# A change to a kernel

A Trainium2 kernel in Tile. Each change is traced through the code before it is run; then its result is given, and at the end why.

## The inputs

From the reference program:

~~~python
D_MODEL = 1024
BATCH = 1
SEQ = 512
DEPTH = 1
HEAD_DIM = 64
D_MIX = D_MODEL
D_MIX_A = D_MIX // 2
D_MIX_B = D_MIX - D_MIX_A
N_HEADS_A = D_MIX_A // HEAD_DIM
DIFF_QK_DIM = HEAD_DIM // 2
N_HEADS_B = D_MIX_B // HEAD_DIM
GQA_GROUP = 4
N_KV_B = N_HEADS_B // GQA_GROUP
D_FF = ((8 * D_MODEL // 3 + 127) // 128) * 128
GRID_W = 64
ROPE_THETA = 10000.0
ROPE_AXIS_DIM = HEAD_DIM // 2
N_BUCKETS = 32
MAX_DISTANCE = 128
Q_BLOCK = 128
EPS = 1e-6
COLS_QA = N_HEADS_A * 2 * DIFF_QK_DIM
COLS_KA = N_HEADS_A * 2 * DIFF_QK_DIM
COLS_VA = N_HEADS_A * HEAD_DIM
COLS_QB = N_HEADS_B * HEAD_DIM
COLS_KB = N_KV_B * HEAD_DIM
COLS_VB = N_KV_B * HEAD_DIM
D_IN_PROJ = COLS_QA + COLS_KA + COLS_VA + COLS_QB + COLS_KB + COLS_VB
_first_inputs = first_inputs
_narrow_inputs = first_inputs
CTX_LEN = 256
RET_W = D_MODEL // 2
RET_HEADS = 4
RET_HEAD_DIM = RET_W // RET_HEADS
RET_CHUNK = 128
ROPE_BASE = 10000.0
ROPE_FREQS = RET_HEAD_DIM // 4
FNET_W = D_MODEL // 4
N_BRANCH = 3
def setup_inputs(seed=0):
    out = dict(first_inputs(seed))
    for name, value in second_inputs(seed + 1).items():
        if name != "x":
            out[name + "_2"] = value
    for name, value in third_inputs(seed + 2).items():
        if name != "x":
            out[name + "_3"] = value
    return out
def setup_inputs(seed=0):
    import zlib
    import numpy as np
    out = dict(_drawn_inputs(seed))
    spreads = {}
    factors = {'c_2': 8.0,
     'ctx_2': 8.0,
     'c_ctx_2': 8.0,
     'w_mod_2': 8.0,
     'b_mod_2': 8.0,
     'g_pre_mix_2': 8.0,
     'g_post_mix_2': 8.0,
     'g_pre_mlp_2': 8.0,
     'g_post_mlp_2': 8.0,
     'w_in_2': 8.0,
     'ret_decay_logit_2': 8.0,
     'sgu_w_s_2': 8.0,
     'sgu_b_s_2': 8.0,
     'sgu_norm_2': 8.0,
     'w_branch_a_2': 8.0,
     'w_branch_b_2': 8.0,
     'w_branch_c_2': 8.0,
     'w_out_2': 8.0,
     'w_up_2': 8.0,
     'w_down_2': 8.0,
     'norm_mix_3': 8.0,
     'short_conv_b_3': 64.0,
     'q_norm_3': 8.0,
     'kv_norm_3': 8.0,
     'qk_norm_q_3': 8.0,
     'qk_norm_k_3': 8.0,
     'filt_b3_3': 4.82,
     'hyena_bias_3': 8.0,
     'out_norm_attn_3': 35.385,
     'out_norm_hyena_3': 39.966,
     'norm_ffn_3': 3.982,
     'ffn_conv_b_3': 4.069,
     'w_ple_gate_3': 2.898,
     'ple_norm_3': 64.0}
    for name, (base, spread) in spreads.items():
        noise = np.random.default_rng([zlib.crc32(name.encode()), seed]).standard_normal(out[name].shape)
        drawn = base * np.exp(spread * noise) if base else spread * noise
        out[name] = __import__('jax').numpy.asarray(drawn.astype(out[name].dtype))
    for name, factor in factors.items():
        out[name] = (out[name] * factor).astype(out[name].dtype)
    return out
~~~

## The kernel

This version passes the check below. Parts that the changes do not touch are left out, as marked.

~~~python
import math
from contextlib import ExitStack, contextmanager
import numpy as np
import concourse.bass as bass
import concourse.tile as tile
from concourse import mybir
F32 = mybir.dt.float32
F32R = mybir.dt.float32r
I32 = mybir.dt.int32
AF = mybir.ActivationFunctionType
ALU = mybir.AluOpType
AX = mybir.AxisListType
# ... lines 13 to 23 left out
class K:
# ... lines 25 to 40 left out
    BANKS = {"mm": "abcdef", "scores": "ab", "scores3": "ab", "abh": "abh", "e": "e", "fh": "fh", "turned": "cd", "out": "ef", "pj": "h", "cdef": "cdef", "st": "g", "bg": "h", "abcd": "abcd", "ef": "ef"}
    def __init__(self, ctx, tc, D):
# ... lines 43 to 45 left out
        self.const = E(tc.tile_pool(name="const", bufs=1))
# ... lines 47 to 52 left out
        self.ident = self.const.tile([128, 128], F32, name="ident")
        nc.sync.dma_start(out=self.ident, in_=D["ident"])
# ... lines 55 to 60 left out
    def t(self, name, dt=F32):
        if name in self.SECOND:
            return self.ph.tile([128, 512], dt, name=name, tag="v", bufs=3)
        return self.tp.tile([128, 512], dt, name=name, tag="u", bufs=self.NU)
# ... lines 65 to 73 left out
    def phase(self, name, side=None):
        old = getattr(self, "ph", None)
        with self.tc.tile_pool(name=name, bufs=1, side=side, reuse_waits="tile") as p:
            self.ph = p
            yield
            self.ph = old
    def psum(self, kind="mm"):
        ring = self.BANKS[kind]
        tag = ring[self.turn.get(kind, 0) % len(ring)]
        self.turn[kind] = self.turn.get(kind, 0) + 1
        return self.ps.tile([128, 512], F32, name=tag, tag=tag, bufs=1)
    def mm3(self, out, pairs):
        self.mm3x(out, pairs, True, True)
    def mm3x(self, out, pairs, first, last):
        n = len(pairs)
        for i, (ah, al, bh, bl) in enumerate(pairs):
            mm = self.nc.tensor.matmul
            mm(out, ah, bh, start=(first and i == 0), stop=False)
            mm(out, ah, bl, start=False, stop=False)
            self.last_mm = mm(out, al, bh, start=False, stop=(last and i == n - 1)).ins
    def weight(self, src, n, nk, own=0):
        nc = self.nc
        pool = self.ph if own else self.wp
        raw = self.ahead.pop(0) if self.ahead else self.raw(src, n)
# ... lines 98 to 109 left out
    def weight_halves(self, src, own):
        nc = self.nc
        raw = self.raw(src, 1024)
# ... lines 113 to 120 left out
    def weight_tiles(self, src, own):
        nc = self.nc
        raw = self.raw(src, 1024)
# ... lines 124 to 130 left out
    def raw(self, src, n):
        r = self.wp.tile([128, 1024], F32, name="wraw", tag="wraw", bufs=self.NW)
        self.nc.sync.dma_start(out=r[:, :n], in_=src)
        return r
    def weight_bg(self, src, eng):
        nc = self.nc
        raw = self.ph.tile([128, 512], F32, name="bwr", tag="bwr", bufs=3)
        nc.sync.dma_start(out=raw, in_=src)
# ... lines 139 to 143 left out
    def split_act(self, x, name, bufs, scale=None):
        nc = self.nc
        pool = self.xp if name == "x" else self.ph
        hi = self.keep(name + "h", bufs, F32R, pool, tag=name)
        lo = self.keep(name + "l", bufs, F32R, pool, tag=name)
        if scale is None:
            nc.scalar.activation(hi, x, AF.Copy)
            nc.vector.tensor_sub(lo, x, f32v(hi))
        else:
            self.last_hi = nc.scalar.activation(hi, x, AF.Copy, scale=scale).ins
            nc.vector.scalar_tensor_tensor(out=lo, in0=x, scalar=scale, in1=f32v(hi), op0=ALU.mult, op1=ALU.subtract)
        return hi, lo
    def rsqrt(self, p, w, scale, eps=EPS, own=False):
        nc = self.nc
        m, y, u, r = ((self.ph if own else self.tp).tile([128, 4 if own else 64], F32, name=n, tag="rs4" if n != "rr" else "rsr", bufs=4 if n != "rr" else 6) for n in ("rm", "ry", "ru", "rr"))
        m, y, u, r = (t[:, :w] for t in (m, y, u, r))
        if eps is EPS:
            nc.vector.tensor_scalar(out=m, in0=p, scalar1=scale, scalar2=EPS, op0=ALU.mult, op1=ALU.add)
        else:
            nc.vector.scalar_tensor_tensor(out=m, in0=p, scalar=scale, in1=eps, op0=ALU.mult, op1=ALU.add)
        nc.scalar.activation(y, m.bitcast(I32), AF.Exp, scale=-0.5 * LN2 / 2 ** 23, bias=self.rs_bias)
        for c, o in ((1.50017, y), (1.5, r)):
            nc.vector.tensor_mul(u, y, y)
            nc.vector.scalar_tensor_tensor(out=u, in0=u, scalar=-0.5, in1=m, op0=ALU.mult, op1=ALU.mult)
            self.last_rs = nc.vector.scalar_tensor_tensor(out=o, in0=u, scalar=c, in1=y, op0=ALU.add, op1=ALU.mult).ins
        return r
    def tok_sums(self, st, s, ind, n, nq=4):
        s = s if isinstance(s, list) else [s]
        for q in range(nq):
            for i, a in enumerate(s):
                self.nc.tensor.matmul(st[:, q * n:q * n + n], a[:, q * 128:q * 128 + 128], ind[:, :n], start=(i == 0), stop=(i == len(s) - 1))
    def rows(self, r, kind="mm"):
        p = self.psum(kind)
        for q in range(4):
            self.last_row = self.nc.tensor.transpose(p[:, q * 128:q * 128 + 128], r[:, q:q + 1].to_broadcast([128, 128]), self.ident).ins
        return p
    def head_rows(self, r, split, kind="mm"):
        nc = self.nc
        n = r.shape[2]
        if n == 2 and not split:
            p = self.psum(kind)
            for q in range(4):
                for h in range(2):
                    nc.tensor.matmul(p[h * 64:h * 64 + 64, q * 128:q * 128 + 128], r[:, q, h:h + 1].to_broadcast([128, 64]), self.ident, start=True, stop=True)
            return p
        e = self.t("hr").rearrange("p (q w) -> p q w", q=4)
        if split:
            for i in range(2):
                nc.gpsimd.tensor_copy(e[:, :, i * 64:i * 64 + 64].rearrange("p q (h d) -> p q h d", h=2), r.unsqueeze(3).to_broadcast([128, 4, 2, 32]))
        else:
            nc.gpsimd.tensor_copy(e.rearrange("p q (h d) -> p q h d", h=n), r.unsqueeze(3).to_broadcast([128, 4, n, 128 // n]))
        p = self.psum(kind)
        for q in range(4):
            nc.tensor.transpose(p[:, q * 128:q * 128 + 128], e[:, q], self.ident)
        return p
    def rstd(self, acc, dim=1024, kind="st", own=False):
        st = self.psum(kind)
        self.tok_sums(st, acc, self.ones, 1)
        return self.rsqrt(st[:, :4], 4, 1.0 / dim, own=own)
    def on_rows(self, r, kind="mm"):
        rb = self.keep("rb", 2, pool=self.xp)
        self.nc.scalar.activation(rb, self.rows(r, kind), AF.Copy)
        return rb
    def sumsq(self, sqs):
        acc = sqs[0]
        for s in sqs[1:]:
            acc = self.acc_sq(acc, s, 1)
        return acc
    def feed_start(self, g):
        self.fg, self.facc, self.fx = g, None, []
        self.fres = self.dr.tile([8, 128, 512], F32, name="resid", tag="resid", bufs=2)
    def feeder(self, g):
        self.feed_start(g)
        return lambda c, x: self.feed(x)
    def feed(self, x):
        nc = self.nc
        c = len(self.fx)
        self.fx.append(self.split_act(x, "x", 16, self.fg[:, c:c + 1]))
        nc.sync.dma_start(out=self.fres[c], in_=x)
        self.facc = self.acc_sq(self.facc, self.sq(x), c)
    def feed_end(self):
        r = self.rstd(self.facc)
        return self.fx, (self.on_rows(r), r), self.fres
    def load_x(self, res, c):
        x = self.ld("xo")
        self.nc.sync.dma_start(out=x, in_=res[c])
        return x
    def sq(self, x):
        s = self.t("sq")
        self.last_sq = self.nc.scalar.activation(s, x, AF.Square).ins
        return s
# ... lines 235 to 249 left out
    def start(self, g):
        nc, xs = self.nc, []
        self.ahead = [self.wp.tile([128, 1024], F32, name="wraw", tag="wraw", bufs=self.NW) for _ in range(2)]
        self.first = 2
        x = self.D["x"]
        for a in range(0, 1024, 512):
            for r, n in zip(self.ahead, ("ffn1_w_gate", "ffn1_w_up")):
                nc.sync.dma_start(out=r[:, a:a + 512], in_=self.D[n][0][:, a:a + 512])
                for _ in range(2 if a else 1):
# ... lines 259 to 265 left out
        xhl = [self.split_act(x, "x", 16, g[:, c:c + 1]) for c, x in enumerate(xs)]
        acc, last_hi = None, self.last_hi
        for c, x in enumerate(xs):
            with self.tc.issue_after(last_hi):
                s = self.sq(x)
# ... lines 271 to 275 left out
        xhl, (rb, rtok), xs = inp
# ... lines 277 to 316 left out
    def bias_rows(self):
        nc = self.nc
        tb = self.ph.tile([32, 8], F32, name="tb")
        nc.sync.dma_start(out=tb, in_=self.D["rel_bias"])
        d1 = self.dr.tile([8, 1024], F32, name="be1")
        d2 = self.dr.tile([128, 8, 1024], F32, name="be2")
        for i in range(2):
            oh = self.ld("oh")
            nc.sync.dma_start(out=oh[:32], in_=self.D["onehot"][:, i * 512:(i + 1) * 512])
            p = self.psum()
            nc.tensor.matmul(p[:8], tb, oh[:32], start=True, stop=True)
            e = self.t("be")
            nc.vector.tensor_scalar(out=e[:8], in0=p[:8], scalar1=-1.0, scalar2=None, op0=ALU.mult)
            nc.sync.dma_start(out=d1[:, i * 512:(i + 1) * 512], in_=e[:8])
        nc.sync.dma_start(out=d2, in_=d1.unsqueeze(0).to_broadcast([128, 8, 1024]))
        return d2
    def neg_lam(self):
        nc = self.nc
        w = self.ph.tile([128, 4, 32], F32, name="lamv")
        nc.sync.dma_start(out=w, in_=self.D["lambda"].to_broadcast([128, 128]))
        pr = self.ph.tile([128, 2, 32], F32, name="lamp")
        nc.vector.tensor_mul(pr[:, 0], w[:, 0], w[:, 1])
        nc.vector.tensor_mul(pr[:, 1], w[:, 2], w[:, 3])
        s = self.ph.tile([128, 2], F32, name="lams")
        nc.vector.reduce_sum(s, pr, axis=AX.X)
        e = self.ph.tile([128, 2], F32, name="lame")
        nc.scalar.activation(e, s, AF.Exp)
        d = self.ph.tile([128, 1], F32, name="lamd")
        nc.vector.tensor_sub(d, e[:, 1:2], e[:, 0:1])
        r = self.ph.tile([128, 1], F32, name="lamr")
        nc.vector.tensor_scalar(out=r, in0=d, scalar1=-(0.8 - 0.6 * math.exp(-0.0)), scalar2=None, op0=ALU.add)
        return r
    def proj(self, src, xhl, nk=8, kind="mm", own=0):
        W = self.weight(src, nk * 128, nk, own)
        p = self.psum(kind)
        self.mm3(p, [W[k] + xhl[k] for k in range(nk)])
        return p
    def attend(self, heads, fill=None, lag=0):
        n, pvs, fin, self.marks = len(heads), [], None, []
        for step in range(4 * n + 4 + lag):
            f, (h, q) = None, divmod(step, 4)
            if h < n:
                unit, vt, odd, dst, done = heads[h]
                if q == 0:
                    pvs.append([None, [], vt, odd, dst, done])
                f = unit(q)
            if fin:
                fin[0].append(fin[1]())
            fin = (pvs[h][1], f) if f else None
            h, kc = divmod(step - 4 - lag, 4)
            if h >= 0:
                pv = pvs[h]
                self.values(pv, kc)
                if kc == 3:
                    self.fold(pv[0], pv[3], pv[4])
                    if pv[5]:
                        pv[5]()
            if fill:
                with self.tc.issue_after(self.marks[-1] if self.marks else self.last_score):
                    next(fill, None)
    def values(self, pv, kc):
        nc = self.nc
        if kc == 0:
            pv[0] = self.psum(self.out)
        o, ps_, vt = pv[:3]
        pt = self.psum("turned")
        for q in range(4):
            nc.tensor.transpose(pt[:, q * 128:(q + 1) * 128], ps_[q][:, kc * 128:(kc + 1) * 128], self.ident)
        if kc in self.PLAIN:
            w = f32v(self.keep("pth", 4, F32R, tag="pt"))
            nc.scalar.activation(w, pt, AF.Copy)
            self.marks.append(nc.tensor.matmul(o, f32v(vt[kc]), w, start=(kc == 0), stop=(kc == 3)).ins)
            return
        hi = self.keep("pth", 4, F32R, tag="pt")
        lo = self.keep("ptl", 4, F32R, tag="pt")
        nc.scalar.activation(hi, pt, AF.Copy)
        nc.vector.tensor_sub(lo, pt, f32v(hi))
        nc.tensor.matmul(o, vt[kc], hi, start=(kc == 0), stop=False)
        self.marks.append(nc.tensor.matmul(o, vt[kc], lo, start=False, stop=(kc == 3)).ins)
    def fold(self, o, odd, dst):
        nc = self.nc
        a, b = (slice(64, 128), slice(0, 64)) if odd else (slice(0, 64), slice(64, 128))
        c = self.t("fold")
        nc.scalar.activation(c[a], o[b], AF.Copy)
        nc.vector.tensor_add(dst[a], o[a], c[a])
    def soft(self, p, mx, sm, e):
        self.nc.scalar.activation(e, p, AF.Exp, scale=-1.0, bias=mx, accum_out=sm)
        return e
    def parts(self, f, name, scale=None):
        nc = self.nc
        hl = self.keep("hl", self.HL, F32R, w=1024).rearrange("p (a w) -> p a w", a=2)
        if scale is None:
            nc.scalar.activation(hl[:, 0], f, AF.Copy)
            nc.vector.tensor_sub(hl[:, 1], f, f32v(hl[:, 0]))
        else:
            nc.scalar.activation(hl[:, 0], f, AF.Copy, scale=scale)
            nc.vector.scalar_tensor_tensor(out=hl[:, 1], in0=f, scalar=scale, in1=f32v(hl[:, 0]), op0=ALU.mult, op1=ALU.subtract)
        d = self.dr.tile([128, 2, 512], F32, name=name, tag=name, bufs=4)
        nc.sync.dma_start(out=d, in_=f32v(hl))
        return d
    def part_rows(self, d, part, row, dims):
        return bass.AP(tensor=d.tensor, offset=d.offset + row * 1024 + part * 512, ap=[[s * 1024, n] for s, n in dims] + [[1, 512]])
    def proj_pieces(self, src, xhl, evac, kind="pj"):
        W = self.weight(src, 1024, 8)
        p = self.psum(kind)
        for k in range(0, 8, 2):
            self.mm3x(p, [W[k] + xhl[k], W[k + 1] + xhl[k + 1]], k == 0, k == 6)
            if k == 6:
                evac(p)
            yield
    def mix1(self, inp, gnext):
        nc, D = self.nc, self.D
        xhl, (rb, rtok), res = inp
        outer = self.ph
        gs = self.ph.tile([128, 1], F32, name="subln")
        nc.vector.tensor_scalar(out=gs, in0=self.vec("diff_subln"), scalar1=1.0 - (0.8 - 0.6 * math.exp(-0.0)), scalar2=None, op0=ALU.mult)
        gq, ind = self.vec("qk_norm1"), self.vec("ind1")
        ocs = [self.keep("oc", 8) for _ in range(8)]
        with self.phase("att"):
            part = self.dr.tile([8, 128, 512], F32, name="part")
            self.heads1(xhl, rb, gq, ind, ocs, lambda: self.half_res(ocs, gs, res, part))
        with self.phase("wo"):
            ohl = self.o_parts(ocs, gs, (6, 2, 7, 3))
            self.feed_start(gnext)
            for c in range(8):
                xo = self.load_x(part, c)
                p = self.proj(D["w_out"][c][:, 512:], ohl, 4)
                xn = self.keep("xn", 8)
                nc.vector.tensor_add(xn, p, xo)
                self.feed(xn)
            return self.feed_end()
    def o_parts(self, ocs, gs, cs, name="o", bufs=8):
        o = {c: self.split_act(ocs[c], name, bufs, gs if c < 4 else None) for c in cs}
        return [o[c] for c in sorted(cs)]
    def half_res(self, ocs, gs, res, part):
        nc, D = self.nc, self.D
        ohl = self.o_parts(ocs, gs, (0, 4, 1, 5), "x", 16)
        for c in range(8):
            x = self.keep("xa", 3)
            nc.sync.dma_start(out=x, in_=res[c])
            W = self.weight(D["w_out"][c][:, :512], 512, 4)
            p = self.psum("pj")
            for k in range(0, 4, 2):
                self.mm3x(p, [W[k] + ohl[k], W[k + 1] + ohl[k + 1]], k == 0, k == 2)
                if k == 2:
                    nc.vector.tensor_add(x, p, x)
                    nc.sync.dma_start(out=part[c], in_=x)
                yield
    def heads1(self, xhl, rb, gq, ind, ocs, rest):
        nc, D = self.nc, self.D
        nlam, brows = self.nlam, self.brows
        cs = self.keep("rope", 1, w=1024).rearrange("p (a w) -> p a w", a=2)
        nc.sync.dma_start(out=cs, in_=D["rope1"])
        def rope(p, c):
            i = int(c == 4)
            f0 = self.t("rf0")
            nc.vector.tensor_mul(f0, p, rb)
            st = self.psum("st")
            self.tok_sums(st, self.sq(f0), ind, 2)
            rr = self.rsqrt(st[:, :8], 8, 1.0 / 64)
            a = self.t("ra")
            nc.vector.scalar_tensor_tensor(out=a, in0=f0, scalar=gq[:, i:i + 1], in1=cs[:, 0], op0=ALU.mult, op1=ALU.mult)
            rot = self.t("rot")
            for x, y in ((slice(0, 64), slice(64, 128)), (slice(64, 128), slice(0, 64))):
                nc.scalar.activation(rot[x], f0[y], AF.Copy, scale=gq[y, i:i + 1])
            nc.gpsimd.tensor_mul(rot, rot, cs[:, 1])
            nc.gpsimd.tensor_add(rot, a, rot)
            p = self.head_rows(rr.rearrange("p (q h) -> p q h", q=4), True, "st")
            f = self.t("rf")
            nc.vector.scalar_tensor_tensor(out=f, in0=p, scalar=1.0 if c == 4 else -0.125, in1=rot, op0=ALU.mult, op1=ALU.mult)
            gds[c] = self.parts(f, "kpd" if c == 4 else "qpd")
        def keys(kv):
            ds = []
            for i in range(2):
                t = self.keep("kg", 3, F32R)
                for r in range(2):
                    for a in range(2):
                        nc.sync.dma_start(out=f32v(t[64 * r + 32 * a:64 * r + 32 * a + 32]), in_=self.part_rows(gds[4], i, 32 * kv + 64 * a, [(1, 32)]))
                ds.append(t)
            return ds
        vt = [self.keep("vt", 5, F32R, w=1024).rearrange("p (q h d) -> p q h d", q=4, h=2) for _ in range(5)]
        def turn_v(p, c):
            f = self.t("vf")
            nc.vector.tensor_mul(f, p, rb)
            p = self.psum("st")
            for q in range(4):
                nc.tensor.transpose(p[:, q * 128:q * 128 + 128], f[:, q * 128:q * 128 + 128], self.ident)
            p = p.rearrange("p (q h d) -> p q h d", q=4, h=2)
            nc.scalar.activation(vt[c][:, :, :, 0:64], p, AF.Copy)
            nc.vector.tensor_sub(vt[c][:, :, :, 64:128], p, f32v(vt[c][:, :, :, 0:64]))
        def scaled(ds, c, tag, p, scale):
            f = self.t("af")
            nc.vector.scalar_tensor_tensor(out=f, in0=p, scalar=scale, in1=rb, op0=ALU.mult, op1=ALU.mult)
            ds[c] = self.parts(f, tag)
        def operand(tag, d, r, order):
            t = self.keep(tag, 4, F32R, tag="op1", w=1024).rearrange("p (r w) -> p r w", r=2)
            for b, o in enumerate(order):
                nc.sync.dma_start(out=f32v(t[32 * b:32 * b + 32]), in_=self.part_rows(d, o, 64 * r, [(1, 32), (32, 2)]))
            return t
        def diff_head(h, sms, q2, k2):
            r = h % 2
            bt = self.keep("btab", 2, w=896)
            nc.sync.dma_start(out=bt, in_=bass.AP(tensor=brows.tensor, offset=brows.offset + 127 + 1024 * h, ap=[[8 * 1024 - 1, 128], [1, 896]]))
            def unit(q):
                mx = self.small("mx", 2, 4)
                es = []
                for s in range(2):
                    p = self.psum("scores")
                    self.last_score = nc.tensor.matmul(p, q2[:96, s, q * 128:(q + 1) * 128], k2[:96, s], start=True, stop=True).ins
                    e0 = self.ld("e0") if s == 0 else self.keep("e1", 12)
                    nc.vector.tensor_tensor_reduce(out=e0, in0=p, in1=bt[:, 384 - 128 * q:896 - 128 * q], scale=1.0, scalar=0.0, op0=ALU.add, op1=ALU.min, accum_out=mx[:, s:s + 1])
                    es.append(self.soft(e0, mx[:, s:s + 1], sms[:, s, q, r:r + 1], e0))
                def weights():
                    rs = self.small("rs", 1, 4)
                    nc.vector.reciprocal(rs, sms[:, 1, q, r:r + 1])
                    nc.vector.scalar_tensor_tensor(out=rs, in0=rs, scalar=nlam, in1=sms[:, 0, q, r:r + 1], op0=ALU.mult, op1=ALU.mult)
                    if q in self.PQ:
                        nc.gpsimd.tensor_scalar(out=es[1], in0=es[1], scalar1=rs, scalar2=None, op0=ALU.mult)
                        nc.gpsimd.tensor_add(es[1], es[1], es[0])
                    else:
                        nc.vector.scalar_tensor_tensor(out=es[1], in0=es[1], scalar=rs, in1=es[0], op0=ALU.mult, op1=ALU.add)
                    return es[1]
                return weights
            return unit
        def gqa_head(r, sms, qt, kt):
            def unit(q):
                mx = self.small("mx", 2, 4)
                p = self.psum("scores")
                for i in range(2):
                    nc.tensor.matmul(p, qt[:, q * 128:(q + 1) * 128], kt[i], start=(i == 0), stop=(i == 1))
                nc.vector.tensor_reduce(out=mx[:, 0:1], in_=p, op=ALU.min, axis=AX.X)
                e = self.soft(p, mx[:, 0:1], sms[:, 0, q, r:r + 1], self.keep("e1", 12))
                return lambda: e
            return unit
        qds, kds, gds, ops = {}, {}, {}, {}
        def lazy(mk):
            box = []
            def unit(q):
                if not box:
                    box.append(mk())
                return box[0](q)
            return unit
        def chunk(kind, c):
            return {"q": (D["w1_in"][c], lambda p: scaled(qds, c, "qdd", p, -(32 ** -0.5))),
                    "k": (D["w1_in"][4 + c], lambda p: scaled(kds, c, "kdd", p, 1.0)),
                    "g": (D["w1_in"][8 + c], lambda p: rope(p, c)),
                    "v": (D["w1_v"][c], lambda p: turn_v(p, c))}[kind]
        def ahead_diff(c, r):
            ops[c, r] = operand("qd", qds[c], r, (0, 0, 1)), operand("kd", kds[c], r, (0, 1, 0))
        def ahead_gqa(c, r):
            if r == 0 and c % 2 == 0:
                kg[c // 2] = keys(c // 2)
            t = self.keep("qg", 2, F32R)
            for i in range(2):
                for a in range(2):
                    nc.sync.dma_start(out=f32v(t[64 * i + 32 * a:64 * i + 32 * a + 32]), in_=self.part_rows(gds[c], i, 32 * r + 64 * a, [(1, 32)]))
            ops[4 + c, r] = t
        def mk_diff(c, r):
            ahead_gqa(c, r)
            return diff_head(2 * c + r, sms[c], *ops[c, r])
        def mk_gqa(c, r):
            if (c, r) != (3, 1):
                ahead_diff(c + r, 1 - r)
            return gqa_head(r, sms[4 + c], ops[4 + c, r], kg[c // 2])
        kg = {}
        sms = [self.ph.tile([128, 2 if c < 4 else 1, 4, 2], F32, name=f"sums{c}") for c in range(8)]
        def normed(c):
            def done():
                ri = self.small("ri", 8)
                nc.vector.reciprocal(ri, sms[c][:, 0].rearrange("p q h -> p (q h)"))
                if c < 4:
                    st = self.psum("st")
                    self.tok_sums(st, self.sq(ocs[c]), ind[:, 2:4], 2)
                    m = self.small("rim", 8)
                    nc.vector.tensor_mul(m, ri, ri)
                    nc.vector.scalar_tensor_tensor(out=m, in0=st[:, :8], scalar=1.0 / 64, in1=m, op0=ALU.mult, op1=ALU.mult)
                    r = self.rsqrt(m, 8, 1.0)
                    nc.vector.tensor_mul(ri, ri, r)
                nc.vector.tensor_mul(ocs[c], ocs[c], self.head_rows(ri.rearrange("p (q h) -> p q h", q=4), False, "st"))
            return done
        for kind, c in (("q", 0), ("k", 0), ("g", 0), ("g", 4), ("v", 0), ("v", 4)):
            src, evac = chunk(kind, c)
            evac(self.proj(src, xhl))
            if kind == "k":
                ahead_diff(0, 0)
        def fill():
            self.pool_lo = True
            for c in range(1, 4):
                for kind in "gqkv":
                    yield from self.proj_pieces(*chunk(kind, c)[:1], xhl, chunk(kind, c)[1])
            yield from rest()
            self.pool_lo = False
        heads = []
        for c in range(4):
            for r in range(2):
                h = 2 * c + r
                heads.append((lazy(lambda c=c, r=r: mk_diff(c, r)), [vt[c][:, q, r] for q in range(4)], r, ocs[c], normed(c) if r else None))
                heads.append((lazy(lambda c=c, r=r: mk_gqa(c, r)), [vt[4][:, q, h // 4] for q in range(4)], r, ocs[4 + c], normed(4 + c) if r else None))
        self.attend(heads, fill(), 2)
    def tok_proj(self, src, lhs, nk, n, ntok, evac, kind="mm"):
        ps = [self.psum(kind) for _ in range(ntok)]
        kp = 1024 // n
        for k0 in range(0, nk, kp):
            kn = min(kp, nk - k0)
            W = self.weight(src[:, k0 * n:(k0 + kn) * n], kn * n, kn)
            for q in range(ntok):
                s = slice(q * 128, (q + 1) * 128)
                self.mm3x(ps[q][:, :n], [(lhs[k0 + k][0][:, s], lhs[k0 + k][1][:, s]) + W[k] for k in range(kn)], k0 == 0, k0 + kn == nk)
        for q in range(ntok):
            evac(q, ps[q])
    def mod_start(self):
        nc = self.nc
        self.mod = self.const.tile([128, 48], F32, name="mod")
        self.modc = self.const.tile([128, 16], F32, name="modc")
        self.sc = []
        for i in range(2):
            c = self.keep("cc", 2, w=1024)
            with self.tc.issue_after(self.last_acc):
                nc.gpsimd.dma_start(out=c, in_=self.D["cc"][i:i + 1].to_broadcast([128, 1024]))
# ... lines 636 to 691 left out
    def ctx_normed(self):
# ... lines 693 to 698 left out
        acc = self.sumsq([self.sq(x) for x in xs])
        a2 = self.t("cacc")
        nc.vector.tensor_add(a2[:, :256], acc[:, :256], acc[:, 256:])
        p = self.psum("st")
        self.tok_sums(p, a2, self.ones, 1, 2)
        r = self.rsqrt(p[:, :2], 2, 1.0 / 1024)
        p = self.psum()
        for q in range(2):
            nc.tensor.transpose(p[:, q * 128:q * 128 + 128], r[:, q:q + 1].to_broadcast([128, 128]), self.ident)
# ... lines 708 to 727 left out
    def ctx_states(self, hl, dec, own):
# ... lines 729 to 739 left out
        for i, evac in enumerate((decayed, values)):
            ps = [self.psum() for _ in range(2)]
            for k0 in range(0, 8, 2):
                src = D["w2_ck"][i][:, k0 * 512:k0 * 512 + 1024]
                W = self.weight_halves(src, own) if k0 < 4 else self.weight(src, 1024, 2)
# ... lines 745 to 747 left out
            for q in range(2):
                evac(q, ps[q])
# ... lines 750 to 780 left out
        with self.tc.issue_after(after), self.tc.manual_schedule(engines={mybir.EngineType.DVE}):
# ... lines 782 to 786 left out
    def acc_sq(self, acc, s, c):
        if acc is None:
# ... lines 789 to 796 left out
    def to_block2(self, gf):
        nc = self.nc
        st = [None, None]
        res = self.dr.tile([8, 128, 512], F32, name="resid", tag="resid", bufs=2)
        def on_chunk(c, x):
            nc.sync.dma_start(out=res[c], in_=x)
            s = self.sq(x)
            s2 = self.t("sq")
            nc.scalar.activation(s2, x, AF.Square, scale=gf[:, c:c + 1])
            st[0] = self.acc_sq(st[0], s, c)
            st[1] = self.acc_sq(st[1], s2, c)
        def finish(xs):
            p = self.psum("st")
            for i in range(2):
                self.tok_sums(p[:, 4 * i:4 * i + 4], st[i], self.ones, 1)
# ... lines 812 to 836 left out
    def fourier_fold(self, xhl):
        nc, D = self.nc, self.D
        fs = []
        for c in range(2):
            p = self.proj(D["w2_f"][c], xhl)
# ... lines 842 to 885 left out
    def sgu(self, xhl, vs, br):
# ... lines 887 to 893 left out
        nc.vector.tensor_tensor(out=vn.rearrange("p (g d) -> p g d", d=64), in0=vs.rearrange("p q (g d) -> p (q g) d", d=64), in1=r.unsqueeze(2).to_broadcast([128, 16, 64]), op=ALU.mult)
# ... lines 895 to 898 left out
        for c in range(2):
            p = self.proj(D["w2_u"][c], xhl)
# ... lines 901 to 918 left out
    def retention(self, xhl, vhl, br):
# ... lines 920 to 935 left out
        def prep(h):
            q = rope(self.proj(D["w2_q"][h], xhl, kind="abcd"), "q")
            qhl = self.split_act(q, "qk", 8)
            k = rope(self.proj(D["w2_k"][h], xhl, kind="abcd"), "k")
# ... lines 940 to 948 left out
            pg = self.proj(D["w2_g"][h], xhl, kind="abcd")
# ... lines 950 to 956 left out
        def inner(h, q, qhl, khl, dt, sg, S):
# ... lines 958 to 978 left out
            st = self.psum("st")
            self.tok_sums(st, self.sq(o), self.ones, 1)
# ... lines 981 to 983 left out
            nc.vector.tensor_mul(f, self.rows(self.rsqrt(st[:, :4], 4, 1.0 / 128), "st"), f)
# ... lines 985 to 990 left out
    def mixer2(self, xhl, res, gf):
# ... lines 992 to 994 left out
        br = [(self.keep("br", 16, F32R), self.keep("br", 16, F32R)) for _ in range(8)]
        with self.phase("brn"):
            vhl = [(self.keep("v2", 8, F32R), self.keep("v2", 8, F32R)) for _ in range(4)]
# ... lines 998 to 1006 left out
        with self.phase("mrg"):
            mg, here = [], self.ph
            brs.enter_context(self.phase("brw"))
            for c in range(8):
                W = self.weight(D["w2_br"][c], 1024, 8, 2)
                acc = None
                for i, a, b in ((1, 4, 6), (2, 6, 8), (0, 0, 4)):
                    pgt = self.proj(D["w2_gate"][8 * i + c], xhl)
# ... lines 1015 to 1020 left out
                    if acc is not None:
# ... lines 1022 to 1034 left out
            A = [self.bu("acc") for _ in range(3)]
# ... lines 1036 to 1040 left out
            for c in range(8):
                p = self.proj(D["w2_out"][c], mg)
                y = self.keep("y2", 8)
                nc.scalar.activation(y, p, AF.Copy, scale=gt[:, c:c + 1])
                ts = A if c == 0 else [self.t("sq") for _ in range(3)]
# ... lines 1046 to 1060 left out
            st = self.psum("bg")
            for i in range(2):
                self.tok_sums(st[:, 4 * i:4 * i + 4], A[1 + i], self.ones, 1)
# ... lines 1064 to 1066 left out
            nc.vector.tensor_mul(m, st[:, 4:8], r)
            nc.vector.scalar_tensor_tensor(out=m, in0=st[:, 0:4], scalar=2.0, in1=m, op0=ALU.mult, op1=ALU.add)
# ... lines 1069 to 1079 left out
            first = [self.psum("abcd") for _ in W]
# ... lines 1081 to 1083 left out
            self.turn["mm"] = 4
# ... lines 1085 to 1099 left out
    def add_post(self, ys, g, r, xos, each):
        nc = self.nc
        with self.tc.manual_schedule(engines={mybir.EngineType.DVE}):
            last = None
            for c in range(8):
# ... lines 1105 to 1109 left out
                else:
                    nc.vector.scalar_tensor_tensor(out=y, in0=y, scalar=gc, in1=r[0], op0=ALU.mult, op1=ALU.mult)
                    if last is not None:
# ... lines 1113 to 1118 left out
    def mlp2(self, xhl, res, first, gnext):
# ... lines 1120 to 1123 left out
        for gi in range(4):
            hs = []
            for j in range(gi * 8, gi * 8 + 8):
                p = first[j] if j < 4 else self.proj(D["w2_up"][j], xhl)
# ... lines 1128 to 1132 left out
            for c in range(8):
                p = self.proj(D["w2_down"][c][:, gi * 1024:gi * 1024 + 1024], hs)
# ... lines 1135 to 1139 left out
                if gi == 3:
                    acc = self.acc_sq(acc, self.sq(ys[c]), c)
# ... lines 1142 to 1158 left out
    def const_pair(self, src, tag="cp", bufs=2):
        t = self.keep(tag, bufs, F32R, w=1024)
        self.nc.gpsimd.dma_start(out=t, in_=src.bitcast(F32R))
        return t[:, :512], t[:, 512:]
    def filters(self):
# ... lines 1164 to 1189 left out
        wo = [self.bl("fwo") for _ in range(2)]
# ... lines 1191 to 1244 left out
    def mix3(self, inp, gnext, kd):
        nc, D = self.nc, self.D
        xhl, (rb, rtok), res = inp
# ... lines 1248 to 1251 left out
        ind = self.vec("ind3")
        ocs = [self.keep("oc", 4) for _ in range(4)]
        us = [self.keep("uy", 4) for _ in range(4)]
        x0d = self.dr.tile([4, 128, 512], F32, name="x0d")
        with self.phase("va3"):
            vt = [self.keep("vt3", 4, F32R, w=1024).rearrange("p (h d) -> p h d", h=8) for _ in range(4)]
            rqc = self.ph.tile([128, 2, 32], F32, name="rqc")
            with self.phase("lat"):
                qp, kp = self.latents(inp, gcq, gckv, gqk, ind, vt, rqc, us, x0d, cw, cb)
            with self.phase("at3"):
                here = self.ph
                with self.phase("lc", "right"):
                    acc = self.aside(here, self.heads3, qp, kp, vt, rqc, ocs)
# ... lines 1265 to 1272 left out
        with self.phase("out3"):
            rows = self.on_rows(ra, "st")
            self.feed_start(gnext)
            with self.tc.issue_after(self.last_op):
                self.half_out("a", ocs, go, rows, xhs, "mm", self.feed)
            return self.feed_end()
    def half_out(self, half, ocs, go, rows, res, kind, feed=None):
        nc = self.nc
        ohl = [self.split_act(ocs[c], "o3" + half, 8, go[:, c:c + 1]) for c in range(4)]
        out = []
        for c in range(8):
# ... lines 1284 to 1289 left out
            p = self.psum(kind)
# ... lines 1291 to 1298 left out
    def latents(self, inp, gcq, gckv, gqk, ind, vt, rqc, us, x0d, cw, cb):
        nc, D = self.nc, self.D
        xhl, (rb, rtok), res = inp
# ... lines 1302 to 1304 left out
        def latent(chunks, g, dim, name):
            out, acc = [], None
            for i, c in enumerate(chunks):
                p = self.proj(D["w3_c"][c], xhl, kind="abcd")
                out.append(self.split_act(p, name, 2 * len(chunks), g[:, i:i + 1]))
                acc = self.acc_sq(acc, self.sq(p), 7 if i == len(chunks) - 1 else i)
            p = self.psum("st")
            self.tok_sums(p, acc, self.ones, 1)
# ... lines 1313 to 1336 left out
        def convs(c):
            def conv(j):
                return self.conv3(self.proj(D["w3_uh"][j], xhl, kind="ef"), rb, cw, cb, j, 3)
# ... lines 1340 to 1345 left out
        cq, _, sq_ = latent(range(6), gcq, 768, "cq")
# ... lines 1347 to 1349 left out
        for i in range(2):
            p = self.proj(D["w3_pe"][i], xhl, kind="abcd")
# ... lines 1352 to 1355 left out
        def ev(q, p):
            pv = p.rearrange("p (h d) -> p h d", h=8)
            nc.scalar.activation(vt[q][:, :, 0:64], pv, AF.Copy, scale=skt[:, q:q + 1])
            nc.vector.scalar_tensor_tensor(out=vt[q][:, :, 64:128], in0=pv, scalar=skt[:, q:q + 1], in1=f32v(vt[q][:, :, 0:64]), op0=ALU.mult, op1=ALU.subtract)
        self.tok_proj(D["w3_v"][0], ckv, 2, 512, 4, ev, "abcd")
        sums = self.psum("st")
        kf = []
        for c in range(4):
            p = self.proj(D["w3_kn"][c], ckv, 2, "abcd")
            f = self.keep("kf", 4)
            nc.vector.tensor_mul(f, p, skv)
            self.tok_sums(sums[:, 8 * c:8 * c + 8], self.sq(f), ind, 2)
            kf.append(f)
        for i in range(2):
            self.tok_sums(sums[:, 32 + 32 * i:64 + 32 * i], self.sq(pe[i]), ind[:, 2:], 8)
        rk = head_rstd(sums).rearrange("p (q h) -> p q h", q=4)
        sums = self.psum("st")
        qp, xx = [], []
        for c in range(6):
            p = self.proj(D["w3_uq"][c], cq, 6, "abcd")
            f = self.keep("q3", 3) if c < 4 else self.keep("qpe", 2)
            nc.vector.tensor_mul(f, p, sq_)
            if c < 4:
                self.tok_sums(sums[:, 8 * c:8 * c + 8], self.sq(f), ind, 2)
                qp.append(self.parts(f, f"q3d{c}", gqk[:, 0, 0:1]))
            else:
                self.tok_sums(sums[:, 32 * c - 96:32 * c - 64], self.sq(f), ind[:, 2:], 8)
# ... lines 1383 to 1402 left out
    def heads3(self, qp, kp, vt, rqc, ocs):
        nc = self.nc
        self.out, self.PLAIN, self.units = "e", self.PLAIN3, []
        def operand(ds, h):
            t = self.keep("op3", 4, F32R, w=1024).rearrange("p (a w) -> p a w", a=2)
            for r0, n, d, row in ((0, 64, ds[h // 2], 64 * (h % 2)), (64, 16, ds[4], 16 * h), (80, 16, ds[5], 16 * h)):
                i = nc.sync.dma_start(out=f32v(t[r0:r0 + n]), in_=d[row:row + n]).ins
                if h <= self.OPH:
                    self.last_op = i
            return t
        def head(h, sms):
            box = []
            def unit(q):
                if not box:
                    box.extend([operand(qp, h), operand(kp, h)])
                qt, kt = box
                mx = self.small("mx", 2, 4)
                p = self.psum("scores3")
                s = slice(q * 128, q * 128 + 128)
                self.mm3(p, [(qt[:96, 0, s], qt[:96, 1, s], kt[:96, 0], kt[:96, 1])])
                self.units.append(self.last_mm)
                nc.vector.reduce_max(mx[:, 0:1], p, axis=AX.X)
                i = q * 8 + h
                nc.vector.tensor_scalar(out=mx[:, 1:2], in0=mx[:, 0:1], scalar1=rqc[:, 1, i:i + 1], scalar2=None, op0=ALU.mult)
                e = self.keep("e3", 8)
                nc.scalar.activation(e, p, AF.Exp, scale=rqc[:, 0, i:i + 1], bias=mx[:, 1:2], accum_out=sms[:, q, h % 2:h % 2 + 1])
                return lambda: e
            return unit
        state = [None]
        heads = []
        for c in range(4):
            sms = self.ph.tile([128, 4, 2], F32, name=f"sums{c}")
            def done(c=c, sms=sms):
                ri = self.small("ri", 8)
                nc.vector.reciprocal(ri, sms.rearrange("p q h -> p (q h)"))
                nc.vector.tensor_mul(ocs[c], ocs[c], self.head_rows(ri.rearrange("p (q h) -> p q h", q=4), False, "st"))
                state[0] = self.acc_sq(state[0], self.sq(ocs[c]), 6)
            for r in range(2):
                h = 2 * c + r
                heads.append((head(h, sms), [v[:, h] for v in vt], r, ocs[c], done if r else None))
        self.attend(heads)
        return state[0]
    def long_conv(self, us, kd, x0d):
        nc, D = self.nc, self.D
        ut = []
        for q in range(4):
            p = self.psum("fh")
            for c in range(4):
                nc.tensor.transpose(p[:, c * 128:c * 128 + 128], us[c][:, q * 128:q * 128 + 128], self.ident)
            hi, lo = self.keep("ut", 8, F32R), self.keep("ut", 8, F32R)
            nc.scalar.activation(hi, p, AF.Copy)
            nc.vector.tensor_sub(lo, p, f32v(hi))
            ut.append((hi, lo))
        Y = [[], []]
        for i in range(4):
            ks = []
            for j in (i, 4 + i) + ((8,) if i == 0 else ()):
                k = self.ld("kfl")
                nc.sync.dma_start(out=k, in_=kd[j])
                ks.append(k)
            kc, ksn, kc2 = ks[0], ks[1], ks[-1] if i == 0 else ks[0]
            ts = []
            M = self.const_pair(D["dct_f"][i])
            for j, muls in enumerate(((kc, ksn), (ksn, kc2))):
                p = self.psum("fh")
                k = 2 * (j != i // 2)
                self.mm3(p, [(M[0][:, j * 256 + q * 128:j * 256 + q * 128 + 128], M[1][:, j * 256 + q * 128:j * 256 + q * 128 + 128]) + ut[k + q] for q in range(2)])
                for k in muls:
                    t = self.keep("hy", 4)
# ... lines 1472 to 1477 left out
        for q in range(2):
# ... lines 1479 to 1485 left out
            a, yt[q], yt[2 + q] = (f32v(self.keep("yt", 8, F32R, tag="ut")) for _ in range(3))
# ... lines 1487 to 1490 left out
        for c in range(4):
            p = self.psum("fh")
            for q in range(4):
                nc.tensor.transpose(p[:, q * 128:q * 128 + 128], yt[q][:, c * 128:c * 128 + 128], self.ident)
# ... lines 1495 to 1500 left out
            if acc is None:
# ... lines 1502 to 1507 left out
    def ple(self):
# ... lines 1509 to 1526 left out
        with late:
            for e in es:
                s = self.bu("psq")
                nc.scalar.activation(s, e, AF.Square)
                if acc is None:
# ... lines 1532 to 1536 left out
        st = self.psum("bg")
        self.tok_sums(st, acc, self.ones, 1)
        r = self.rsqrt(st[:, :4], 4, 1.0 / 1024)
# ... lines 1540 to 1546 left out
    def ffn_conv(self, inp):
        nc, D = self.nc, self.D
        xhl, (rb, rtok), res = inp
# ... lines 1550 to 1558 left out
        for gi, gn in enumerate((8, 7, 7)):
            hs = []
            for j in range(j0, j0 + gn):
                g = self.conv3(self.proj(D["w3_up"][j], xhl), rb, cw, cb, j)
                u = self.conv3(self.proj(D["w3_up"][22 + j], xhl), rb, cw, cb, 22 + j)
# ... lines 1564 to 1570 left out
            for c in range(8):
                p = self.proj(D["w3_down"][c][:, j0 * 128:(j0 + gn) * 128], hs, gn)
# ... lines 1573 to 1583 left out
    def gate_out(self, xs, xhl, ed, out):
        nc, D = self.nc, self.D
        for c in range(8):
            e = self.ld("ple")
            nc.sync.dma_start(out=e, in_=ed[c])
            p = self.proj(D["w3_pg"][c], xhl)
# ... lines 1590 to 1596 left out
def program(tc, outs, D, first=0, last=9):
    with ExitStack() as ctx:
# ... lines 1599 to 1620 left out
        if first <= 0:
            with k.phase("f1"):
                def mod():
                    n = next(count)
# ... lines 1625 to 1698 left out
def panels(w):
    Kd, N = w.shape
# ... lines 1701 to 1709 left out
def shape_consts():
    C = {"ident": np.eye(128, dtype=np.float32)}
# ... lines 1712 to 1777 left out
def moving(w, n):
    Kd, N = w.shape
# ... lines 1780 to 1845 left out
def kernel(**inputs):
# ... lines 1847 to 1850 left out
    D = {n: nc.dram_tensor(n, a.shape, mybir.dt.from_np(a.dtype), kind="ExternalInput").ap() for n, a in arrays.items()}
    out = nc.dram_tensor("out", (8, 128, T), F32, kind="ExternalOutput").ap()
# ... lines 1853 to 1856 left out
~~~

## The check

Each version is built for the chip and then run in the instruction-level simulator with its race detector on. The run must end, and the outputs must be finite and agree with the reference within bounds. A version can fail by a data race, a semaphore race, a deadlock, NaN or inf, wrong values, a read of memory that it has not written, or a refusal by the build. The simulator fills memory that was never written with NaN and refuses most reads of bytes that still belong to an earlier tile. Tile gives a tile its slot at its first write; tiles of one tag take their slots in the order in which the code first writes them, while other ready work may be reordered; a deadlock over slots is found when the kernel is built.

## Change 1, to the kernel above

~~~diff
--- before.py
+++ after.py
@@ -178,23 +178,11 @@
             self.last_row = self.nc.tensor.transpose(p[:, q * 128:q * 128 + 128], r[:, q:q + 1].to_broadcast([128, 128]), self.ident).ins
         return p
     def head_rows(self, r, split, kind="mm"):
-        nc = self.nc
-        n = r.shape[2]
-        if n == 2 and not split:
-            p = self.psum(kind)
-            for q in range(4):
-                for h in range(2):
-                    nc.tensor.matmul(p[h * 64:h * 64 + 64, q * 128:q * 128 + 128], r[:, q, h:h + 1].to_broadcast([128, 64]), self.ident, start=True, stop=True)
-            return p
-        e = self.t("hr").rearrange("p (q w) -> p q w", q=4)
-        if split:
-            for i in range(2):
-                nc.gpsimd.tensor_copy(e[:, :, i * 64:i * 64 + 64].rearrange("p q (h d) -> p q h d", h=2), r.unsqueeze(3).to_broadcast([128, 4, 2, 32]))
-        else:
-            nc.gpsimd.tensor_copy(e.rearrange("p q (h d) -> p q h d", h=n), r.unsqueeze(3).to_broadcast([128, 4, n, 128 // n]))
+        nc, n = self.nc, r.shape[2]
         p = self.psum(kind)
         for q in range(4):
-            nc.tensor.transpose(p[:, q * 128:q * 128 + 128], e[:, q], self.ident)
+            w = r[:, q].unsqueeze(1).unsqueeze(3).to_broadcast([128, 2, 2, 32]) if split else r[:, q].unsqueeze(2).to_broadcast([128, n, 128 // n])
+            nc.tensor.matmul(p[:, q * 128:q * 128 + 128], w, self.ident, start=True, stop=True)
         return p
     def rstd(self, acc, dim=1024, kind="st", own=False):
         st = self.psum(kind)
~~~

### Trace

1. The diff has one hunk, in `head_rows`.
   - The `n == 2 and not split` branch goes. It made eight matmuls of M = 64 into halves of one PSUM bank.
   - The tile `e = self.t("hr")`, tag "u" or "v", goes with its `nc.gpsimd.tensor_copy` fills.
   - The four `nc.tensor.transpose` calls of `e[:, q]` become four `nc.tensor.matmul` calls. The stationary operand `w` is a broadcast view of `r[:, q]`, the moving operand is `self.ident`, and both flags are True.
   - The psum tile `p` keeps its kind and tag. No semaphore is written by hand.

2. The printed callers fix the shapes. `rope` passes `rr.rearrange("p (q h) -> p q h", q=4)` with rr 8 wide and split True, so r is [128, 4, 2]. `normed` and the `done` of `heads3` pass `ri`, also 8 wide, with split False, so r is again [128, 4, 2]. Any other callers lie in left-out lines. The old body already read `r.shape[2]` and four values of q, so r is 3-D there too.

3. Does the split view give the same columns? `r[:, q]` is [128, 2]; `unsqueeze(1)` gives [128, 1, 2]; `unsqueeze(3)` gives [128, 1, 2, 1]; the broadcast gives [128, 2, 2, 32] with free steps 0, 1, 0. Column i·64 + h·32 + d takes r[:, q, h].
   - Column 0 takes h = 0, column 40 takes h = 1, column 64 takes h = 0 and column 127 takes h = 1.
   - The old copies filled `e[:, :, i * 64:i * 64 + 64]` for i = 0, 1 as (h d) with d = 32, which is the same map.
   - No element outside the two of `r[:, q]` is addressed. The order agrees.

4. Does the other view agree? `r[:, q].unsqueeze(2)` is [128, 2, 1], broadcast to [128, 2, 64]. Column h·64 + d takes head h. The old branch wrote head h to partitions `h * 64:h * 64 + 64`. For general n, column h·(128 // n) + d matches the old `"p q (h d) -> p q h d"` layout. It closes on `to_broadcast([128, n, 128 // n])`.

5. What does the product compute? The Trainium skill's TensorE page gives lhsT.T @ rhs, so p[m, q·128 + t] = sum over k of w[k, m]·ident[k, t] = w[t, m], the value of token t on row m. A transpose of `e[:, q]` gives the same element.
   - For q = 0, 1 and 3 the columns are 0..127, 128..255 and 384..511, one 2 KiB bank in all.
   - The arithmetic changes from a transpose to fp32 products with 1 and 0. Both operands are F32: `rsqrt` makes its tiles F32 and `ident` is F32. The removed branch did the same arithmetic on the softmax reciprocals.
   - Could zero times a bad value spread NaN? Only if r holds inf or NaN. `ri` comes from sums of exponentials and `rr` from mean squares plus EPS, where a bad value would already spoil its own column. Values close.

6. PSUM flags: every matmul has `start=True`, so each clears the bits of the bank on its quadrants and overwrites its own columns. The second of the four clears the bits of the first, but nothing accumulates afterwards, and the PSUM page says bits are cleared and data are not. The output is 128 partitions from 0, so all of p[:, 0:512] is written before `nc.vector` reads it. No byte is left unwritten.

7. Who writes r before the matmul? In `rope` the last `scalar_tensor_tensor` of `rsqrt` writes `r[:, :8]`. In `normed` `nc.vector.reciprocal` writes `ri`, then for c < 4 `tensor_mul(ri, ri, r)`. In `heads3` only the reciprocal does. These are tracked tile accesses, so the PE read waits on DVE. The broadcast reads the same tile through zero steps, as `rows` does with `r[:, q:q + 1].to_broadcast`. No race is seen.

8. Slots: the "hr" tile disappears, so tags "u" or "v" have one first write fewer per affected call, and no other tile's first-write order changes. In the split path r is now held until the PE reads it, not until the Pool copy ends. Can that close a cycle?
   - In `rope`, `st` in bank g is read by the first DVE op of `rsqrt`. Then `p` takes bank g, and the matmuls need only `rr` and that release. `p` is released by the `scalar_tensor_tensor` into `f`.
   - None of these waits on a later "rsr" tile. With 6 "rsr" buffers the seventh waits only until one of the six before it is free, and their readers here are earlier in code order. The chain runs backwards only.
   - Calls inside `fill` lie under `issue_after(self.marks[-1] ...)`, whose target is an earlier matmul. The new matmuls are on PE as the transposes were. No new forward edge arises.

9. Neighbours: on Pool, `tensor_copy` into `e` is gone. In `rope` the Pool `tensor_mul` and `tensor_add` on `rot` remain, and DVE waits on them by tile tracking. Nothing waited on "hr" besides the removed transposes. On PE the bank before is read by DVE only, and the next use of g waits for that read.

10. Is the operand legal? K is 128 partitions with dim 0 untouched, there are 128 columns, and the output is 512 bytes per partition in one bank. The new point is the number of free dims: `[2, 2, 32]` is three, `[n, 128 // n]` two.
   - The Trainium skill's SBUF page describes an operand as a start address with step and count pairs in a 4-D layout, and records stationary operands with a second free step as run. Three free dims fit that layout.
   - The zero step was already used in `r[:, q, h:h + 1].to_broadcast([128, 64])` as a stationary operand.
   - The fast weight load's single column step is for non-FP32 weights, so it does not apply.
   - Whether the builder accepts three free dims on the stationary side is not stated. The removed h loop, which avoided a two-dim weight, leaves doubt. This stays a risk, not a finding.

11. Weighing: column maps, values, slots and ordering all close. The riskiest new access is `w` with free dims [2, 2, 32], supported by the 4-D operand layout but not by a rule about matmul weights in particular. The forecast is a pass; the alternative, if any, is a refusal of that operand by the build.

Verdict before the run: it passes the check (chance of passing: 62 in 100).

### Result

The version was refused by the build.

~~~text
AssertionError: matmul: the stationary operand (lhsT) lowers to [[64, 128], [0, 2], [1, 2], [0, 32]], which must be a [K, M] pattern with exactly one free dimension (got 4 dims including the partition dim); slice or rearrange lhsT so its free dims merge (the compiler back end: "RHS AP can only have one free dimension")
  line 587, in heads1: evac(self.proj(src, xhl))
  line 550, in <lambda>: "g": (D["w1_in"][8 + c], lambda p: rope(p, c)),
  line 472, in rope: p = self.head_rows(rr.rearrange("p (q h) -> p q h", q=4), True, "st")
  line 185, in head_rows: nc.tensor.matmul(p[:, q * 128:q * 128 + 128], w, self.ident, start=True, stop=True)
~~~

## Trying a fix

The message refuses the stationary operand that line 185 receives from `rope`: row step 64 over 128 partitions, then free dims [0, 2], [1, 2], [0, 32]. They come from the change's `to_broadcast([128, 2, 2, 32])`; steps 0, 1, 0 cannot merge, and one free dimension is allowed. Step 10 left this only as a risk. The other view is the same slip: [1, n], [0, 128 // n] cannot merge when n exceeds 1. A repair can take one head per weight, as `r[:, q, h:h + 1]` with one zero step, placed in its own output rows. Split needs four blocks of 32, n = 2 two of 64. Blocks under 32 rows would start off the 0/32/64/96 column tiles; a left-out caller likely passes n = 8, so only those need the staged copy.

~~~diff
--- before.py
+++ after.py
@@ -180,8 +180,17 @@
     def head_rows(self, r, split, kind="mm"):
         nc, n = self.nc, r.shape[2]
+        w = 32 if split else 128 // n
+        if w < 32:
+            e = self.t("hr").rearrange("p (q w) -> p q w", q=4)
+            nc.gpsimd.tensor_copy(e.rearrange("p q (h d) -> p q h d", h=n), r.unsqueeze(3).to_broadcast([128, 4, n, w]))
+            p = self.psum(kind)
+            for q in range(4):
+                nc.tensor.transpose(p[:, q * 128:q * 128 + 128], e[:, q], self.ident)
+            return p
         p = self.psum(kind)
         for q in range(4):
-            w = r[:, q].unsqueeze(1).unsqueeze(3).to_broadcast([128, 2, 2, 32]) if split else r[:, q].unsqueeze(2).to_broadcast([128, n, 128 // n])
-            nc.tensor.matmul(p[:, q * 128:q * 128 + 128], w, self.ident, start=True, stop=True)
+            for j in range(128 // w):
+                h = j % n
+                nc.tensor.matmul(p[j * w:j * w + w, q * 128:q * 128 + 128], r[:, q, h:h + 1].to_broadcast([128, w]), self.ident, start=True, stop=True)
         return p
     def rstd(self, acc, dim=1024, kind="st", own=False):
~~~

Each direct weight now has one zero-step free dimension, the form that the removed M = 64 branch used. Split blocks j = 0 to 3 take heads 0, 1, 0, 1, and all 128 rows by 512 columns are written. `start=True` clears only bits, and nothing accumulates later. The new risk is M = 32 output at partitions 32 and 96 with K = 128, which the Trainium skill's TensorE page supports. The staged path is the original one, so a pass is likely. Chance of passing: 85 in 100.

The patched version passed the check.

The pass confirms that one-head weights build and that M = 32 outputs at partitions 0, 32, 64 and 96 give right values; the patched version was not run on a chip. The patch cures the fault. It gives up one matmul per q: four with `split`, two for n = 2. The staged branch for `w < 32` keeps the Pool copy and rests on a guess at a left-out caller; no run tested it alone.

## Why change 1 failed

The deciding rule is that a plain matmul's stationary operand keeps exactly one free dimension after merging. It comes from the build's message, not from the general operand layout on the SBUF page. Before the change, `nc.gpsimd.tensor_copy` wrote the repetition into `e`, so that `e[:, q]` had one free dimension, and the n = 2 branch took one head per matmul. The refusal of the view without `split` was not run.

On a chip. The build refuses this version, so no program exists and nothing reaches a chip.

The trace in hindsight. Step 10 went wrong. It counted the dimensions correctly, then concluded "Three free dims fit that layout", taking the 4-D operand layout of the SBUF page as permission for matmul weights. That layout bounds operands in general. Step 11 repeats the slip when it calls `w` "supported by the 4-D operand layout".

The same step noticed that the removed h loop "avoided a two-dim weight" and left it as a doubt. The printed code carried more: `rows` passes `r[:, q:q + 1].to_broadcast([128, 128])`, and the split case went through Pool copies into `e`. Each keeps one free dimension, which pointed to a refusal without proving the rule. The patched version keeps that form and moves the repetition into separate output rows.

Step 9's "Nothing waited on "hr" besides the removed transposes" is also too broad: a later tile of that tag could wait for its slot. Step 8 treats that slot pressure correctly as removed. Step 9's "the bank before is read by DVE only" is too broad as well: `turn_v` also takes bank g, and `nc.scalar.activation` reads it there besides DVE. Tile tracks both readers, so this did not decide the result.

To carry over. When a change replaces a materialised tile by a broadcast view as matmul's stationary operand, write out its [step, count] pairs and merge what merges; outside the DoubleRow modes the build accepts exactly one free dimension there, whatever a general operand layout allows.
